# Two-layer transformer step: modulated feed-forward, differential attention and latent attention

A Trainium2 kernel in raw Bass, and a series of changes to it. Each change is traced through the code, then its result is given.

The kernel issues an instruction stream per engine inside one `nc.Block()` and orders the streams with counting semaphores alone. Weight panels are split into `w_hi` and `w_lo` by the scalar and Pool engines, and the tensor engine multiplies them with `h_hi` and `h_lo` in three-term products into the eight banks of `ps`. The `mla` part handles `U = 2 * MLA_HEADS` = 32 units: scores of unit `u` sit in bank `u % 4`, the vector engine's `top(u)` derives the negated maximum `nm`, the scalar engine's `exps(u)` writes `me` and the row sums `rs`, and `scale(u)` writes the normalised `ma`. The transposed weights come back through banks 4 and 5, where `evac_aT(u)` copies them to `maT`. The buffers `nm`, `mx`, `rs` and `me` rotate over three slots by `u % 3`, and counts such as `mnm_ready`, `mexp_done` and `mt_ready` tie each unit's steps together.

## The inputs

The reference program's inputs, by name, type and shape:

~~~text
x_prompt: float32 [1, 128, 1024]
x_sample: float32 [1, 256, 1024]
c: float32 [1, 1024]
cache_diff_k: float32 [1, 1, 128, 8, 2, 64]
cache_diff_v: float32 [1, 1, 128, 8, 128]
cache_mla_ckv: float32 [1, 1, 128, 256]
cache_mla_kpe: float32 [1, 1, 128, 32]
c_ctx: float32 [1024]
w_mod: float32 [2, 1024, 9216]
b_mod: float32 [2, 9216]
norm_g: float32 [2, 3, 1024]
ffn_w_in: float32 [2, 2, 1024, 5632]
ffn_w_out: float32 [2, 2, 2816, 1024]
diff_w_qkv: float32 [1, 1024, 3072]
diff_q_norm: float32 [1, 64]
diff_k_norm: float32 [1, 64]
diff_lambda: float32 [1, 4, 64]
diff_subln: float32 [1, 128]
diff_w_o: float32 [1, 1024, 1024]
mla_w_down: float32 [1, 1024, 1056]
mla_q_a_norm: float32 [1, 768]
mla_kv_a_norm: float32 [1, 256]
mla_w_q_up: float32 [1, 768, 1536]
mla_w_kv_up: float32 [1, 256, 2048]
mla_q_norm: float32 [1, 96]
mla_k_norm: float32 [1, 96]
mla_w_o: float32 [1, 1024, 1024]
~~~

## The kernel

This version passes the check below. Parts that the changes do not touch are left out, as marked.

~~~python
import math
from contextlib import ExitStack
import concourse.bass as bass
from concourse import mybir
import numpy as np
F32 = mybir.dt.float32
F32R = mybir.dt.float32r
ALU = mybir.AluOpType
ACT = mybir.ActivationFunctionType
AX = mybir.AxisListType
D = 1024
FF = 2816
P = 128
KD = D // P
KF = FF // P
T = 384
LAT = slice(0, 256)
CTX = slice(256, 384)
SEGS = ((0, CTX), (1, LAT))
NB = T // P
EPS = 1e-6
DEPTH = 2
DIFF_HEADS, DIFF_HD, DIFF_VD = 8, 64, 128
MLA_HEADS, NOPE, ROPE, MLA_VD = 16, 64, 32, 64
QK = NOPE + ROPE
Q_RANK, KV_RANK = 768, 256
DIFF_SCALE = DIFF_HD ** -0.5
MLA_SCALE = QK ** -0.5
LAM_INIT = 0.8 - 0.6 * math.exp(-0.3 * 0)
ROW = 512
_ORDER = [("in", 0, KF, 16 * P), ("out", 0, 2 * KD, 11 * P), ("qkv", 0, 12, 4 * ROW), ("wo", 0, 4, 16 * P),
# ... lines 32 to 34 left out
PHASE = {}
# ... lines 36 to 39 left out
PANELS = _n
START = 2
H_START = 4
MODS = DEPTH * 9 * KD
FIRST_MODS = 2 * KD
MOD_PLAN = {("in", 0): 4, ("out", 0): 2, ("in", 1): 2, ("out", 1): 4, ("in", 2): 2, ("out", 2): 4}
MODS_OF = {}
# ... lines 47 to 51 left out
def build_step(nc, d, o):
    ctx = ExitStack()
    with ctx:
        def sem(name):
            return ctx.enter_context(nc.semaphore(name))
        def sb(name, shape, dt=F32, where=ctx):
            return where.enter_context(nc.sbuf_tensor(name, shape, dt))
        x = sb("x", [P, KD, T])
        h_hi = sb("h_hi", [P, KD, T], F32R)
        h_lo = sb("h_lo", [P, KD, T], F32R)
        w_raw = sb("w_raw", [P, 2, 16 * P])
        w_hi = sb("w_hi", [P, 2, 16 * P], F32R)
# ... lines 64 to 80 left out
        epsc = sb("epsc", [P, 1])
        nhalf = sb("nhalf", [P, 8])
        ssq = sb("ssq", [P, 32])
        rms = sb("rms", [P, 32])
# ... lines 85 to 114 left out
        with ExitStack() as part:
            v_all = sb("v_all", [P, 4, D], where=part)
            dqT = sb("dqT", [P, DIFF_HEADS, T], where=part)
            dkT = sb("dkT", [P, DIFF_HEADS, 4 * P], where=part)
            with ExitStack() as part2:
                qn = sb("qn", [P, NB, D], where=part2)
                kn = sb("kn", [P, 4, D], where=part2)
                sq3 = sb("sq3", [P, NB, ROW], where=part2)
            with ExitStack() as part2:
# ... lines 124 to 126 left out
                aT = sb("aT", [P, 2, ROW], where=part2)
                oraw = sb("oraw", [P, 2, NB, DIFF_VD], where=part2)
                onrm = sb("onrm", [P, 2, NB, DIFF_VD], where=part2)
                osq = sb("osq", [P, NB, DIFF_VD], where=part2)
                oss = sb("oss", [P, 2, NB], where=part2)
                ovar = sb("ovar", [P, 2, NB], where=part2)
                orin = sb("orin", [P, 2, NB], where=part2)
                otf = sb("otf", [P, 2, T], where=part2)
        early.close()
        with ExitStack() as part:
# ... lines 137 to 153 left out
                ddiag = mqn[:, 0, 0:2 * T]
                kpT = mqn[0:ROPE, 2, 0:T]
                drb = mqn[:, 1, 0:2 * T].rearrange("p (r t) -> p r t", r=2)
                ckvf = sb("ckvf", [P, 2, T], where=part2)
            with ExitStack() as part2:
                mkT = sb("mkT", [P, MLA_HEADS, 4 * P], where=part2)
                msq4 = mkT[:, 12:16, :]
                with ExitStack() as part3:
                    mkn = sb("mkn", [P, 2, 4, 8, QK], where=part3)
                with ExitStack() as part3:
                    me = sb("me", [P, 3, ROW], where=part3)
                    ma = sb("ma", [P, 2, ROW], where=part3)
                    maT = sb("maT", [P, 2, ROW], where=part3)
        ps = ctx.enter_context(nc.psum_tensor("ps", [P, 8, ROW], F32))
        small_in = sem("small_in")
        cond_in = sem("cond_in")
        x_in = sem("x_in")
        params_in = sem("params_in")
        diff_in = sem("diff_in")
        mla_in = sem("mla_in")
        out_done = sem("out_done")
        y_done = sem("y_done")
        w_loaded = [sem(f"w_loaded{i}") for i in range(2)]
        w_hi_done = sem("w_hi_done")
        w_lo_done = sem("w_lo_done")
        panel_used = sem("panel_used")
        wmf_loaded = [sem(f"wmf_loaded{i}") for i in range(FIRST_MODS)]
        wm_loaded = {(ph, q): sem(f"wm_loaded_{ph[0]}{ph[1]}_{q}")
                     for ph, (_, mods) in MODS_OF.items() for q in range(mods)}
        pool_consts = sem("pool_consts")
        dve_consts = sem("dve_consts")
        cond_ready = sem("cond_ready")
        out_ready = sem("out_ready")
        mod_step = sem("mod_step")
        res_step = sem("res_step")
        ss_ready = sem("ss_ready")
        var_ready = sem("var_ready")
        rstd_ready = sem("rstd_ready")
        diag_ready = sem("diag_ready")
        bc_ready = sem("bc_ready")
        h_tmp = sem("h_tmp")
        h_aff = sem("h_aff")
        h_hi_done = sem("h_hi_done")
        h_lo_done = sem("h_lo_done")
        gains = sem("gains")
        silu_done = sem("silu_done")
        prod_ready = sem("prod_ready")
        g_hi_done = sem("g_hi_done")
        g_ready = sem("g_ready")
        lam_step = sem("lam_step")
        lam_exp = sem("lam_exp")
        dve = sem("dve")
        proj_free = sem("proj_free")
        sq_done = sem("sq_done")
        red_done = sem("red_done")
        rms_done = sem("rms_done")
        heads_ready = sem("heads_ready")
        v_done = sem("v_done")
        tr_ready = sem("tr_ready")
        tr_done = sem("tr_done")
        k_out = sem("k_out")
        s_ready = sem("s_ready")
        nm_ready = sem("nm_ready")
        exp_done = sem("exp_done")
        a_done = sem("a_done")
        t_ready = sem("t_ready")
        at_done = sem("at_done")
        pv_ready = sem("pv_ready")
        o_done = sem("o_done")
        osq_done = sem("osq_done")
        on_done = sem("on_done")
        oT_ready = sem("oT_ready")
        oT_f = sem("oT_f")
        oT_hi = sem("oT_hi")
        oT_lo = sem("oT_lo")
        ovar_ready = sem("ovar_ready")
        orin_ready = sem("orin_ready")
        kpw_done = sem("kpw_done")
        dvar_ready = sem("dvar_ready")
# ... lines 233 to 268 left out
        def src_of(name, i):
            arr = d[{"in": "w_in", "out": "w_out", "qkv": "w_qkv", "wo": "w_o", "down": "w_down",
                     "qup": "w_qup", "kvup": "w_kvup"}[name]]
            return arr[i] if name in ("in", "out", "wo") else arr
# ... lines 273 to 275 left out
        RES_BASE = {ph: KD * (n + 1) for n, ph in enumerate(residuals)}
        C_BANK = (0, 1, 2, 6, 7, 3, 6, 7)
        def mdst(t):
            if t < 12:
                return mqT[:, 4 * (t // 3):4 * (t // 3) + 4, (t % 3) * P:(t % 3 + 1) * P]
            g, slot = divmod(t - 12, 4)
            return mkT[0:QK, 4 * g:4 * g + 4, slot * P:(slot + 1) * P]
        def ddst(t):
            if t < 6:
                return dqT[:, 4 * (t // 3):4 * (t // 3) + 4, (t % 3) * P:(t % 3 + 1) * P]
            g, slot = divmod(t - 6, 4)
            return dkT[:, 4 * g:4 * g + 4, slot * P:(slot + 1) * P]
        PIECES = (((0, 0, (0, 1, 2)), (2, 3 * P, (3,))), ((1, 0, (0, 1, 2)),))
        def pieces(u):
            return PIECES[u % 2]
        def exps_upto(u, per):
            return per * (3 * (u // 2) + (2 if u % 2 == 0 else 3))
        def h_val(n, k):
            return H_START + KD * n + k + 1
        block = ctx.enter_context(nc.Block())
        @block.sync
        def _(sp):
# ... lines 298 to 336 left out
            sp.wait_ge(y_done, 16 * (KD // 2))
        @block.gpsimd
        def _(pool):
            nc.gpsimd.memset(ident[:], 0.0).then_inc(pool_consts, 1)
            nc.gpsimd.memset(ones[:], 1.0).then_inc(pool_consts, 1)
            pool.wait_ge(pool_consts, 2)
            nc.gpsimd.affine_select(out=ident[:], in_=ident[:], compare_op=ALU.not_equal, fill=1.0, base=0,
                                    pattern=[[-1, P]], channel_multiplier=1).then_inc(pool_consts, 1)
            def low(n, slot, width):
                pool.wait_ge(w_hi_done, n + 1)
                nc.gpsimd.tensor_tensor(w_lo[:, slot, 0:width], w_raw[:, slot, 0:width],
                                        w_hi[:, slot, 0:width].bitcast(F32), ALU.subtract).then_inc(w_lo_done, 1)
            def norm(n):
                pool.wait_ge(var_ready, n + 1)
                nc.gpsimd.tensor_tensor(rstd[:], var[:], nhalf[:, 0:NB], ALU.pow).then_inc(rstd_ready, 1)
                base, count, width = PHASE[norms[n]]
                low(base + (n > 0), int(n > 0), width)
                with pool.Fori(0, 2) as i:
                    for b in range(4):
                        pool.wait_ge(h_hi_done, i * 4 + (KD * n + b + 1))
                        nc.gpsimd.tensor_tensor(h_lo[:, i * 4 + b, :], hf[:, b, :],
                                                h_hi[:, i * 4 + b, :].bitcast(F32),
                                                ALU.subtract).then_inc(h_lo_done, 1)
                if n == 0:
                    low(1, 1, width)
            def lows(name, i):
                base, count, width = PHASE[name, i]
                with pool.Fori(1, count // 2) as it:
                    for s in range(2):
                        low(base + it * 2 + s, s, width)
            def second_low(name, i):
                base, count, width = PHASE[name, i]
                low(base + 1, 1, width)
            def next_low(name, i):
                base, count, width = PHASE[name, i]
                low(base, 0, width)
            norm(0)
            lows("in", 0)
            next_low("out", 0)
            second_low("out", 0)
            lows("out", 0)
            next_low("qkv", 0)
            norm(1)
            lows("qkv", 0)
            next_low("wo", 0)
            second_low("wo", 0)
            for h in range(DIFF_HEADS + 1):
                if h < DIFF_HEADS:
                    pool.wait_ge(ovar_ready, h + 1)
                    nc.gpsimd.tensor_tensor(orin[:, h % 2, :], ovar[:, h % 2, :], nhalf[:, 0:NB],
                                            ALU.pow).then_inc(orin_ready, 1)
                    pool.wait_ge(orin_ready, h + 1)
                    if h >= 2:
                        pool.wait_ge(oT_ready, h - 1)
                    nc.gpsimd.tensor_tensor(onrm[:, h % 2], oraw[:, h % 2],
                                            orin[:, h % 2, :].unsqueeze(2).to_broadcast([P, NB, DIFF_VD]),
                                            ALU.mult).then_inc(on_done, 1)
                if h >= 1:
                    pool.wait_ge(oT_hi, h)
                    nc.gpsimd.tensor_tensor(h_lo[:, h - 1, :], otf[:, (h - 1) % 2, :],
                                            h_hi[:, h - 1, :].bitcast(F32), ALU.subtract).then_inc(oT_lo, 1)
            lows("wo", 0)
            next_low("in", 1)
            norm(2)
            lows("in", 1)
            next_low("out", 1)
            second_low("out", 1)
            lows("out", 1)
            next_low("in", 2)
            norm(3)
            lows("in", 2)
            next_low("out", 2)
            second_low("out", 2)
            lows("out", 2)
            next_low("down", 0)
            norm(4)
            lows("down", 0)
            next_low("qup", 0)
            pool.wait_ge(dvar_ready, 1)
            nc.gpsimd.tensor_tensor(drin[:].rearrange("p a b -> p (a b)"), dvar[:].rearrange("p a b -> p (a b)"),
                                    nhalf[:, 0:2 * NB], ALU.pow).then_inc(drin_ready, 1)
            second_low("qup", 0)
            for j in range(KD):
                pool.wait_ge(cT_hi, j + 1)
                src = hf[:, j % 4, :] if j < 6 else ckvf[:, j - 6, :]
                nc.gpsimd.tensor_tensor(h_lo[:, j, :], src, h_hi[:, j, :].bitcast(F32),
                                        ALU.subtract).then_inc(cT_lo, 1)
            lows("qup", 0)
            next_low("kvup", 0)
            second_low("kvup", 0)
            next_low("wo", 1)
            second_low("wo", 1)
            lows("wo", 1)
            next_low("in", 3)
# ... lines 431 to 436 left out
        def _(act):
            def high(n, slot, width):
                act.wait_ge(w_loaded[slot], (n - slot) * 8 + 16)
                act.wait_ge(panel_used, n + 1)
                nc.scalar.activation(w_hi[:, slot, 0:width], w_raw[:, slot, 0:width], ACT.Copy).then_inc(w_hi_done, 1)
            def high_of(name, i, k):
                base, count, width = PHASE[name, i]
                high(base + k, k % 2, width)
            def h_high(n):
                if n > 0:
                    high_of(*norms[n], 1)
                with act.Fori(0, 2) as i:
                    for b in range(4):
                        act.wait_ge(h_aff, i * 8 + (2 * KD * n + 2 * b + 2))
                        nc.scalar.activation(h_hi[:, i * 4 + b, :], hf[:, b, :], ACT.Copy).then_inc(h_hi_done, 1)
            def ffn_in(f):
                base, count, width = PHASE["in", f]
                def silu(i, b):
                    act.wait_ge(panel_used, i * 2 + (START + base + b + 1))
                    nc.scalar.activation(sg[:, b, :], ps[:, 2 * b, 0:T], ACT.Silu).then_inc(silu_done, 1)
# ... lines 457 to 475 left out
            def wo(l, after):
                high_of("wo", l, 2)
                high_of("wo", l, 3)
                high_of(*after, 0)
            def diff():
                U = 2 * DIFF_HEADS
                def exps(u):
                    act.wait_ge(nm_ready, u + 1)
                    for j, (qb, at, slots) in enumerate(pieces(u)):
                        cols = slice(at, at + len(slots) * P)
                        for c in range(2):
                            n = 2 * j + c
                            nc.scalar.activation(e[:, u % 3, c, cols], ps[:, 2 * (u % 3) + c, cols], ACT.Exp,
                                                 bias=nm[:, u % 3, n:n + 1], scale=DIFF_SCALE,
                                                 accum_out=rs[:, u % 3, n:n + 1]).then_inc(exp_done, 1)
                act.wait_ge(dve_consts, 1)
                high_of("qkv", 0, 2)
                for c in range(6):
# ... lines 494 to 497 left out
                    else:
# ... lines 499 to 502 left out
                        act.wait_ge(k_out, 16)
                        exps(0)
                    act.wait_ge(panel_used, START + base + 2 * c + 2)
                    if c < 4:
# ... lines 507 to 522 left out
                def evac_aT(u):
                    n = ROW if u % 2 == 0 else T
                    act.wait_ge(t_ready, u + 1)
                    if u >= 2:
                        act.wait_ge(pv_ready, u - 1)
                    nc.scalar.activation(aT[:, u % 2, 0:n], ps[:, 6, 0:n], ACT.Copy).then_inc(at_done, 1)
                def out_squares(u):
                    act.wait_ge(o_done, u + 1)
                    for qb, at, slots in pieces(u):
                        nc.scalar.activation(osq[:, qb, :], oraw[:, (u // 2) % 2, qb, :], ACT.Square,
                                             accum_out=oss[:, (u // 2) % 2, qb:qb + 1]).then_inc(osq_done, 1)
                def out_head(h):
                    act.wait_ge(oT_f, h + 1)
                    nc.scalar.activation(h_hi[:, h, :], otf[:, h % 2, :], ACT.Copy).then_inc(oT_hi, 1)
                exps(1)
                exps(2)
                for u in range(U + 5):
                    if u < U:
                        evac_aT(u)
                    if u + 3 < U:
                        exps(u + 3)
                    if 2 <= u <= U + 1:
                        out_squares(u - 2)
                    if u >= 6 and u % 2 == 0:
                        out_head(u // 2 - 3)
            def mla():
# ... lines 549 to 562 left out
                for j in range(KD):
                    act.wait_ge(cT_f, j + 1)
                    src = hf[:, j % 4, :] if j < 6 else ckvf[:, j - 6, :]
                    nc.scalar.activation(h_hi[:, j, :], src, ACT.Copy).then_inc(cT_hi, 1)
                act.dma_start(o["new_ckvT"].rearrange("k p t -> p k t"), ckvf[:, :, CTX]).then_inc(out_done, 16)
                high_of("qup", 0, 2)
# ... lines 569 to 584 left out
                def evac(t):
                    act.wait_ge(mtr_ready, t + 1)
                    nc.scalar.activation(mdst(t), ps[0:QK, 6 + t % 2, :].rearrange("p (h t) -> p h t", h=4),
                                         ACT.Copy).then_inc(mtr_act, 1)
# ... lines 589 to 593 left out
                def key_squares(half):
                    act.wait_ge(kv_keys, half + 1)
                    if half:
                        act.wait_ge(mred_done, 5)
                    nc.scalar.activation(msq4, ps[:, 2:6, :], ACT.Square).then_inc(msq_done, 1)
                def key_roots(half):
                    act.wait_ge(mred_done, 5 + half)
                    nc.scalar.activation(rms[:, 0:32], ssq[:, 0:32], ACT.Sqrt, bias=epsc[:, 0:1],
                                         scale=1.0 / QK).then_inc(mrms_done, 1)
                values(0)
                key_squares(0)
                high_of("wo", 1, 0)
                key_roots(0)
                values(1)
                key_squares(1)
                evac(0)
                evac(1)
                key_roots(1)
                for t in range(2, 20):
                    evac(t)
                high_of("wo", 1, 1)
                U = 2 * MLA_HEADS
                def exps(u):
                    act.wait_ge(mnm_ready, u + 1)
                    for j, (qb, at, slots) in enumerate(pieces(u)):
                        cols = slice(at, at + len(slots) * P)
                        nc.scalar.activation(me[:, u % 3, cols], ps[:, u % 4, cols], ACT.Exp,
                                             bias=nm[:, u % 3, j:j + 1], scale=MLA_SCALE,
                                             accum_out=rs[:, u % 3, j:j + 1]).then_inc(mexp_done, 1)
                def evac_aT(u):
                    n = ROW if u % 2 == 0 else T
                    act.wait_ge(mt_ready, u + 1)
                    if u >= 2:
                        act.wait_ge(mpv_ready, u - 1)
                    nc.scalar.activation(maT[:, u % 2, 0:n], ps[:, 4 + u % 2, 0:n], ACT.Copy).then_inc(mat_done, 1)
                exps(0)
                exps(1)
                for t in range(20, 28, 2):
                    evac(t)
                for u in range(U):
                    evac_aT(u)
                    if u + 2 < U:
                        exps(u + 2)
            for dst, name in ((bmod, "b_mod"), (norm_g, "norm_g")):
                act.dma_start(dst[:], d[name]).then_inc(small_in, 16)
            for dst, name in ((ropes, "ropes"), (gq, "gq"), (gm, "gm"), (subg, "subg"), (gdown, "gdown"),
                              (lamp, "lamp"), (kpw, "kpw")):
                act.dma_start(dst[:], d[name]).then_inc(params_in, 16)
            act.wait_ge(cond_in, 16)
            nc.scalar.activation(cond[:], cond[:], ACT.Silu).then_inc(cond_ready, 1)
            high_of("in", 0, 0)
            h_high(0)
            high_of("in", 0, 1)
            ffn_in(0)
            ffn_out(0, ("qkv", 0))
            act.wait_ge(panel_used, START + PHASE["qkv", 0][0])
            act.wait_ge(mod_step, 2 * MODS_OF["in", 1][0])
            act.dma_start(kn[:, 0, :], d["cache_k"]).then_inc(diff_in, 16)
            act.dma_start(v_all[:, 0, :], d["cache_v"]).then_inc(diff_in, 16)
            h_high(1)
            diff()
            wo(0, ("in", 1))
            h_high(2)
            ffn_in(1)
            ffn_out(1, ("in", 2))
            h_high(3)
            ffn_in(2)
            ffn_out(2, ("down", 0))
            act.wait_ge(panel_used, START + PHASE["down", 0][0])
            act.dma_start(cck[:], d["cache_ckv"]).then_inc(mla_in, 16)
            act.dma_start(kpe[:, 0, :], d["cache_kpe"]).then_inc(mla_in, 16)
            h_high(4)
            mla()
            wo(1, ("in", 3))
            h_high(5)
            ffn_in(3)
            ffn_out(3, None)
        @block.vector
        def _(v):
            nc.vector.memset(epsc[:], EPS).then_inc(dve_consts, 1)
            nc.vector.memset(nhalf[:], -0.5).then_inc(dve_consts, 1)
            v.sem_inc(panel_used, START)
            v.sem_inc(prod_ready, START)
# ... lines 677 to 693 left out
            def mod_ring(ph, i, part, parts):
                first_mod, mods = MODS_OF.get(ph, (0, 0))
                for q in range(part * mods // parts, (part + 1) * mods // parts):
                    mod_chunk(i * mods + (first_mod + q), wm[:, q, :], (wm_loaded[ph, q], i * 16 + 16))
            def norm(n, layer, part):
                shift, scale = 72 * layer + 24 * part, 72 * layer + 24 * part + 8
                def invert():
                    v.wait_ge(ss_ready, n + 1)
                    nc.vector.tensor_scalar(var[:], ps[:, 7, 0:NB], 1.0 / D, EPS, ALU.mult,
                                            ALU.add).then_inc(var_ready, 1)
                    v.wait_ge(rstd_ready, n + 1)
                    for b in range(NB):
                        nc.vector.tensor_scalar(diag[:, b, :], ident[:], rstd[:, b:b + 1], None,
                                                ALU.mult).then_inc(diag_ready, 1)
                def one_plus_scale(ks):
                    nc.vector.scalar_tensor_tensor(gmul[:, ks], modc[:, scale + ks.start:scale + ks.stop, :], 1.0,
                                                   norm_g[:, 3 * layer + part, ks], ALU.add,
                                                   ALU.mult).then_inc(gains, 1)
                def chunk(i, b):
                    v.wait_ge(h_lo_done, i * 4 + (KD * n + b + 1))
                    nc.vector.tensor_tensor(hf[:, b, :], x[:, i * 4 + b, :], ps[:, 6, 0:T],
                                            ALU.mult).then_inc(h_tmp, 1)
                    v.wait_ge(h_tmp, i * 4 + (KD * n + b + 1))
                    for s, seg in SEGS:
                        nc.vector.tensor_scalar(hf[:, b, seg], hf[:, b, seg], gmul[:, bass.ds(i * 4 + b, 1), s],
                                                modc[:, bass.ds(i * 4 + (shift + b), 1), s], ALU.mult,
                                                ALU.add).then_inc(h_aff, 1)
                if n == 0:
                    invert()
                    v.wait_ge(cond_ready, 1)
                    v.wait_ge(small_in, 32)
                    for k in range(KD):
                        for s, q in enumerate((KD + k, k)):
                            mod_chunk(q, wm_first[:, q, :], (wmf_loaded[q], 16), before=2 * k + s)
                        v.wait_ge(mod_step, 4 * k + 4)
                        for q in (KD + k, k):
                            nc.vector.tensor_tensor(modc[:, q, :], modc[:, q, :], bmod[:, q, :],
                                                    ALU.add).then_inc(gains, 1)
                        v.wait_ge(gains, 3 * k + 2)
                        one_plus_scale(slice(k, k + 1))
                        v.wait_ge(gains, 3 * k + 3)
                        if k == 0:
                            v.wait_ge(bc_ready, 1)
                        chunk(k // 4, k % 4)
                    return
                v.wait_ge(mod_step, 2 * (scale + 8))
                nc.vector.tensor_tensor(modc[:, shift:scale + 8, :], modc[:, shift:scale + 8, :],
                                        bmod[:, shift:scale + 8, :], ALU.add).then_inc(gains, 1)
                v.wait_ge(gains, gain_count["norm", n] - 1)
                one_plus_scale(slice(0, KD))
                invert()
                v.wait_ge(gains, gain_count["norm", n])
                v.wait_ge(bc_ready, n + 1)
                with v.Fori(0, 2) as i:
                    for b in range(4):
                        chunk(i, b)
# ... lines 750 to 790 left out
            def ffn_in(f):
                base = PHASE["in", f][0]
                with v.Fori(0, KF // 2) as i:
                    for b in range(2):
# ... lines 795 to 803 left out
                        nc.vector.tensor_tensor(g_lo[:, i * 2 + b, :], prod[:, b, :],
                                                g_hi[:, i * 2 + b, :].bitcast(F32), ALU.subtract).then_inc(g_ready, 1)
            count = [0]
            def step(ins):
                count[0] += 1
                ins.then_inc(dve, 1)
                v.wait_ge(dve, count[0])
# ... lines 811 to 824 left out
            def diff():
# ... lines 826 to 857 left out
                U = 2 * DIFF_HEADS
                def top(u):
                    v.wait_ge(s_ready, u + 1)
                    for j, (qb, at, slots) in enumerate(pieces(u)):
                        ins = nc.vector.tensor_reduce(mx[:, u % 3, 2 * j:2 * j + 2],
                                                      ps[:, 2 * (u % 3):2 * (u % 3) + 2, at:at + len(slots) * P],
                                                      AX.X, ALU.max)
                    n = 2 * len(pieces(u))
                    step(ins)
                    nc.vector.tensor_scalar(nm[:, u % 3, 0:n], mx[:, u % 3, 0:n], -DIFF_SCALE, None,
                                            ALU.mult).then_inc(nm_ready, 1)
# ... lines 869 to 888 left out
                def out_copy(u):
                    h = u // 2
                    v.wait_ge(pv_ready, u + 1)
                    if h >= 2:
                        v.wait_ge(on_done, h - 1)
                    dst, n = (oraw[:, h % 2, 0::2, :], 2) if u % 2 == 0 else (oraw[:, h % 2, 1:2, :], 1)
                    nc.vector.tensor_copy(dst, ps[:, 7, 0:n * P].rearrange("p (b t) -> p b t", b=n)
# ... lines 896 to 898 left out
                top(1)
                top(2)
                for u in range(U + 4):
                    if u < U:
# ... lines 903 to 905 left out
                    if u >= 4 and u % 2 == 0:
                        h = u // 2 - 2
                        v.wait_ge(osq_done, 3 * h + 3)
                        nc.vector.tensor_scalar(ovar[:, h % 2, :], oss[:, h % 2, :], 1.0 / DIFF_VD, EPS, ALU.mult,
                                                ALU.add).then_inc(ovar_ready, 1)
                    if u + 3 < U:
                        top(u + 3)
                    if u >= 5 and u % 2 == 1:
                        h = (u - 5) // 2
                        v.wait_ge(oT_ready, h + 1)
                        if h >= 2:
                            v.wait_ge(oT_lo, h - 1)
                        nc.vector.tensor_scalar(otf[:, h % 2, :], ps[:, 6, 0:T], subg[:, 0:1],
                                                1.0 - LAM_INIT, ALU.mult, ALU.mult).then_inc(oT_f, 1)
            def square_latent(n):
# ... lines 921 to 928 left out
            def mla():
                v.wait_ge(mla_in, 32)
                nc.vector.tensor_copy(cck_hi[:], cck[:]).then_inc(cck_step, 1)
                v.wait_ge(cck_step, 1)
                nc.vector.tensor_tensor(cck_lo[:], cck[:], cck_hi[:].bitcast(F32), ALU.subtract).then_inc(cck_step, 1)
                v.wait_ge(kpe_prod, 1)
                nc.vector.tensor_copy(kpT, ps[0:ROPE, 6, 0:T]).then_inc(kpT_ready, 1)
# ... lines 936 to 953 left out
                step(nc.vector.tensor_tensor(kpg[:], kpe[:],
                                             gm[:, 1, NOPE:QK].unsqueeze(1).to_broadcast([P, 4, ROPE]), ALU.mult))
                for b in range(2):
                    rope(kpg[:, 1 + b:2 + b, :], 1, 8, 64, b)
# ... lines 958 to 966 left out
                for c in range(4):
# ... lines 968 to 974 left out
                    for b in range(NB):
                        t4 = mqn[:, b, c * T:(c + 1) * T].rearrange("p (g e) -> p g e", g=4)
                        ins = nc.vector.tensor_tensor(t4, ps[:, b0 + b, 0:T].rearrange("p (g e) -> p g e", g=4),
                                                      rinv[:, 4 * b:4 * b + 4].unsqueeze(2).to_broadcast([P, 4, QK]),
                                                      ALU.mult)
                        if b < 2:
# ... lines 981 to 983 left out
                    for b in range(NB):
                        t4 = mqn[:, b, c * T:(c + 1) * T].rearrange("p (g e) -> p g e", g=4)
                        step(nc.vector.tensor_tensor(t4, t4, gm[:, 0, :].unsqueeze(1).to_broadcast([P, 4, QK]),
                                                     ALU.mult))
                        if b < 2:
                            rope(t4[:, :, NOPE:QK], 4, 8, 64, b)
                    v.sem_inc(mheads, 1)
                for half in range(2):
# ... lines 992 to 994 left out
                    s4 = ssq[:, 0:32].rearrange("p (b g) -> p b g", b=4)
                    nc.vector.tensor_tensor(s4, s4, kpss[:].unsqueeze(2).to_broadcast([P, 4, 8]),
                                            ALU.add).then_inc(mred_done, 1)
                    v.wait_ge(mrms_done, 5 + half)
# ... lines 999 to 1002 left out
                    for b in range(4):
                        ins = nc.vector.tensor_tensor(mkn[:, half, b, :, 0:NOPE],
                                                      ps[:, 2 + b, :].rearrange("p (g e) -> p g e", g=8),
                                                      r4[:, b, :].unsqueeze(2).to_broadcast([P, 8, NOPE]), ALU.mult)
                    ins.then_inc(kbank_free, 1)
                    for b in range(4):
                        nc.vector.tensor_tensor(mkn[:, half, b, :, NOPE:QK],
                                                kpg[:, b, :].unsqueeze(1).to_broadcast([P, 8, ROPE]),
                                                r4[:, b, :].unsqueeze(2).to_broadcast([P, 8, ROPE]), ALU.mult)
                    v.wait_ge(kbank_free, half + 1)
                    for b in range(4):
                        ins = nc.vector.tensor_tensor(mkn[:, half, b, :, 0:NOPE], mkn[:, half, b, :, 0:NOPE],
                                                      gm[:, 1, 0:NOPE].unsqueeze(1).to_broadcast([P, 8, NOPE]),
                                                      ALU.mult)
                    step(ins)
                    v.sem_inc(mkheads, 1)
                U = 2 * MLA_HEADS
                def top(u):
                    v.wait_ge(ms_ready, u + 1)
                    for j, (qb, at, slots) in enumerate(pieces(u)):
                        ins = nc.vector.tensor_reduce(mx[:, u % 3, j:j + 1], ps[:, u % 4, at:at + len(slots) * P],
                                                      AX.X, ALU.max)
                    n = len(pieces(u))
                    step(ins)
                    nc.vector.tensor_scalar(nm[:, u % 3, 0:n], mx[:, u % 3, 0:n], -MLA_SCALE, None,
                                            ALU.mult).then_inc(mnm_ready, 1)
                top(0)
                top(1)
                for t in range(21, 28, 2):
                    v.wait_ge(mtr_ready, t + 1)
                    nc.vector.tensor_copy(mdst(t), ps[0:QK, 7, :].rearrange("p (h t) -> p h t", h=4)
                                          ).then_inc(mtr_dve, 1)
                def scale(u):
                    n = len(pieces(u))
                    v.wait_ge(mexp_done, exps_upto(u, 1))
                    step(nc.vector.reciprocal(ri[:, u % 3, 0:n], rs[:, u % 3, 0:n]))
                    if u >= 2:
                        v.wait_ge(mt_ready, u - 1)
                    for j, (qb, at, slots) in enumerate(pieces(u)):
                        cols = slice(at, at + len(slots) * P)
                        ins = nc.vector.tensor_scalar(ma[:, u % 2, cols], me[:, u % 3, cols],
                                                      ri[:, u % 3, j:j + 1], None, ALU.mult)
                    ins.then_inc(ma_done, 1)
                for u in range(U + 2):
                    if u < U:
                        scale(u)
                    if u + 2 < U:
                        top(u + 2)
                    if u >= 5 and u % 4 == 1:
                        pr = u // 4 - 1
                        bank = 6 + pr % 2
                        v.wait_ge(mpv_ready, 4 * pr + 4)
                        nc.vector.tensor_copy(h_hi[:, pr, :], ps[:, bank, 0:T]).then_inc(mo_hi, 1)
                        v.wait_ge(mo_hi, pr + 1)
                        nc.vector.tensor_tensor(h_lo[:, pr, :], ps[:, bank, 0:T],
                                                h_hi[:, pr, :].bitcast(F32), ALU.subtract).then_inc(mo_lo, 1)
            v.wait_ge(x_in, 16)
            squares_all = wm[:].rearrange("p a b -> p (a b)")[:, 0:KD * T].rearrange("p (k t) -> p k t", k=KD)
            nc.vector.tensor_tensor(squares_all, x[:], x[:], ALU.mult).then_inc(res_step, 4 * KD - 1)
            v.wait_ge(res_step, 4 * START + 4 * KD - 1)
            nc.vector.tensor_reduce(sqacc[:], squares_all.rearrange("p k t -> p t k"), AX.X,
                                    ALU.add).then_inc(res_step, 1)
            norm(0, 0, 0)
            v.wait_ge(params_in, 112)
            nc.vector.tensor_tensor(lamt[:], lamp[:, 0::2, :], lamp[:, 1::2, :], ALU.mult).then_inc(lam_step, 1)
            v.wait_ge(lam_step, 1)
            nc.vector.tensor_reduce(lams[:], lamt[:], AX.X, ALU.add).then_inc(lam_step, 1)
            nc.vector.tensor_copy(kpw_hi[:], kpw[:]).then_inc(kpw_done, 1)
            v.wait_ge(kpw_done, 1)
            nc.vector.tensor_tensor(kpw_lo[:], kpw[:], kpw_hi[:].bitcast(F32), ALU.subtract).then_inc(kpw_done, 1)
            ffn_in(0)
            residual(0, 0, 0, 0.5)
            norm(1, 0, 1)
            diff()
            residual(1, 0, 1, 1.0)
            norm(2, 0, 2)
            ffn_in(1)
            residual(2, 0, 2, 0.5)
            norm(3, 1, 0)
            ffn_in(2)
            residual(3, 1, 0, 0.5)
# ... lines 1084 to 1090 left out
        def _(pe):
            def mm3(out, l_hi, l_lo, r_hi, r_lo, first, last):
                nc.tensor.matmul(out, l_hi, r_hi, start=first, stop=False)
                nc.tensor.matmul(out, l_hi, r_lo, start=False, stop=False)
                return nc.tensor.matmul(out, l_lo, r_hi, start=False, stop=last)
            def norm(n):
                pe.wait_ge(res_step, 4 * (START + KD * (n + 1)))
                for b in range(NB):
                    mm = nc.tensor.matmul(ps[:, 7, b:b + 1], sqacc[:, b * P:(b + 1) * P], ones[:, 0:1],
                                          start=True, stop=True)
                mm.then_inc(ss_ready, 1)
                for b in range(NB):
                    pe.wait_ge(diag_ready, NB * n + b + 1)
                    mm = nc.tensor.matmul(ps[:, 6, b * P:(b + 1) * P], ones[:], diag[:, b, :], start=True,
                                          stop=True)
                mm.then_inc(bc_ready, 1)
            def w_tile(slot, t, n=P):
                return w_hi[:, slot, t * n:(t + 1) * n], w_lo[:, slot, t * n:(t + 1) * n]
            def ffn_in(f, n):
                base = PHASE["in", f][0]
                with pe.Fori(0, KF // 2) as i:
                    for b in range(2):
                        pe.wait_ge(w_lo_done, i * 2 + (base + b + 1))
                        pe.wait_ge(prod_ready, i * 2 + (KF * f + b + 1))
                        for k in range(KD):
                            if b == 0:
                                pe.wait_ge(h_lo_done, h_val(n, k))
                            for half in range(2):
                                mm = mm3(ps[:, 2 * b + half, 0:T], *w_tile(b, KD * half + k), h_hi[:, k, :],
                                         h_lo[:, k, :], k == 0, k == KD - 1)
                        mm.then_inc(panel_used, 1)
            def ffn_out(f):
# ... lines 1123 to 1136 left out
            def wo(layer, parts, before=None):
                base = PHASE["wo", layer][0]
                rb = RES_BASE["wo", layer]
                for i in range(2):
                    for pn in range(2):
                        pe.wait_ge(w_lo_done, i * 2 + (base + pn + 1))
                        pe.wait_ge(res_step, i * 16 + (4 * (rb + 2 * pn - 1) + 2))
                        if pn == 0:
                            for k in range(KD):
# ... lines 1146 to 1149 left out
                                for b in range(2):
                                    mm = mm3(ps[:, 4 + b, 0:T], *w_tile(pn, KD * b + k), h_hi[:, k, :],
                                             h_lo[:, k, :], k == 0, k == KD - 1)
                            mm.then_inc(panel_used, 1)
                        else:
                            for b in range(2):
                                for k in range(KD):
                                    mm = mm3(ps[:, 2 + b, 0:T], *w_tile(pn, KD * b + k), h_hi[:, k, :],
                                             h_lo[:, k, :], k == 0, k == KD - 1)
                                mm.then_inc(out_ready if b == 0 else panel_used, 1)
            def project(s, kh, per, width, hk, banks, first, last, waits=None):
                for kk in range(per):
                    if waits is not None:
                        pe.wait_ge(waits[0], waits[1] + kh * per + kk)
                    for blk in range(NB):
                        k = hk + kh * per + kk
                        mm = mm3(ps[:, banks + blk, 0:width], h_hi[:, k, blk * P:(blk + 1) * P],
                                 h_lo[:, k, blk * P:(blk + 1) * P], *w_tile(s, kk, width),
                                 first and kk == 0, last and kk == per - 1)
                return mm
            def diff():
                base = PHASE["qkv", 0][0]
                def half(i, c, kh):
                    pe.wait_ge(w_lo_done, i * 4 + (base + 2 * c + kh + 1))
                    project(kh, kh, 4, ROW, 0, 3 * c, kh == 0, kh == 1,
                            (h_lo_done, h_val(1, 0)) if c == 0 else None).then_inc(panel_used, 1)
                def free(i, c):
                    pe.wait_ge(proj_free, i * 2 + (c + 1))
# ... lines 1178 to 1199 left out
                U = 2 * DIFF_HEADS
# ... lines 1201 to 1231 left out
                def out_turn(h):
                    pe.wait_ge(on_done, h + 1)
                    for b in range(NB):
                        mm = nc.tensor.transpose(ps[:, 6, b * P:(b + 1) * P], onrm[:, h % 2, b, :], ident[:])
                    mm.then_inc(oT_ready, 1)
                free(2, 1)
                half(2, 1, 0)
# ... lines 1239 to 1264 left out
            def mla():
# ... lines 1266 to 1318 left out
                def evacuated(t):
                    if t < 20:
                        return mtr_act, t + 1
                    return (mtr_dve, (t - 20) // 2 + 1) if t % 2 else (mtr_act, 20 + (t - 20) // 2 + 1)
# ... lines 1323 to 1338 left out
                V_BANKS, K_BANKS = (6, 7, 0, 1), (2, 3, 4, 5)
# ... lines 1340 to 1360 left out
                U = 2 * MLA_HEADS
# ... lines 1362 to 1441 left out
def kernel(x_prompt, x_sample, c, cache_diff_k, cache_diff_v, cache_mla_ckv, cache_mla_kpe, c_ctx,
# ... lines 1443 to 1447 left out
    A = np.asarray
    def every(a, *shape):
        return np.broadcast_to(A(a).reshape((1,) + shape), (P,) + shape)
# ... lines 1451 to 1483 left out
    d = {k: nc.dram_tensor("in_" + k, a.shape, F32, kind="ExternalInput").ap() for k, a in arrays.items()}
    o = {k: nc.dram_tensor("out_" + k, s, F32, kind="ExternalOutput").ap() for k, s in outs.items()}
# ... lines 1486 to 1493 left out
~~~

## The check

Each version is built for the chip and then run in the instruction-level simulator with its race detector on. The run must end, and the outputs must be finite and agree with the reference within bounds. A version can fail by a data race (a PSUM bank conflict among them), a semaphore race, a deadlock, NaN or inf, wrong values, a read of memory that it has not written, or a refusal by the build. The simulator fills memory that was never written with NaN and refuses most reads of bytes that still belong to an earlier tile.

## Change 1, to the kernel above

This one passes the check and is taken as given; a later change starts from it.

~~~diff
--- before.py
+++ after.py
@@ -380,21 +380,19 @@
             lows("qkv", 0)
             next_low("wo", 0)
             second_low("wo", 0)
-            for h in range(DIFF_HEADS + 1):
-                if h < DIFF_HEADS:
-                    pool.wait_ge(ovar_ready, h + 1)
-                    nc.gpsimd.tensor_tensor(orin[:, h % 2, :], ovar[:, h % 2, :], nhalf[:, 0:NB],
-                                            ALU.pow).then_inc(orin_ready, 1)
-                    pool.wait_ge(orin_ready, h + 1)
-                    if h >= 2:
-                        pool.wait_ge(oT_ready, h - 1)
-                    nc.gpsimd.tensor_tensor(onrm[:, h % 2], oraw[:, h % 2],
-                                            orin[:, h % 2, :].unsqueeze(2).to_broadcast([P, NB, DIFF_VD]),
-                                            ALU.mult).then_inc(on_done, 1)
-                if h >= 1:
-                    pool.wait_ge(oT_hi, h)
-                    nc.gpsimd.tensor_tensor(h_lo[:, h - 1, :], otf[:, (h - 1) % 2, :],
-                                            h_hi[:, h - 1, :].bitcast(F32), ALU.subtract).then_inc(oT_lo, 1)
+            for h in range(DIFF_HEADS):
+                pool.wait_ge(ovar_ready, h + 1)
+                nc.gpsimd.tensor_tensor(orin[:, h % 2, :], ovar[:, h % 2, :], nhalf[:, 0:NB],
+                                        ALU.pow).then_inc(orin_ready, 1)
+                pool.wait_ge(orin_ready, h + 1)
+                if h >= 2:
+                    pool.wait_ge(oT_ready, h - 1)
+                nc.gpsimd.tensor_tensor(onrm[:, h % 2], oraw[:, h % 2],
+                                        orin[:, h % 2, :].unsqueeze(2).to_broadcast([P, NB, DIFF_VD]),
+                                        ALU.mult).then_inc(on_done, 1)
+                pool.wait_ge(oT_hi, h + 1)
+                nc.gpsimd.tensor_tensor(h_lo[:, h, :], otf[:, h % 2, :], h_hi[:, h, :].bitcast(F32),
+                                        ALU.subtract).then_inc(oT_lo, 1)
             lows("wo", 0)
             next_low("in", 1)
             norm(2)
@@ -1043,11 +1041,12 @@
                         ins = nc.vector.tensor_scalar(ma[:, u % 2, cols], me[:, u % 3, cols],
                                                       ri[:, u % 3, j:j + 1], None, ALU.mult)
                     ins.then_inc(ma_done, 1)
+                top(2)
                 for u in range(U + 2):
                     if u < U:
                         scale(u)
-                    if u + 2 < U:
-                        top(u + 2)
+                    if u + 3 < U:
+                        top(u + 3)
                     if u >= 5 and u % 4 == 1:
                         pr = u // 4 - 1
                         bank = 6 + pr % 2
~~~

## Change 2, to the kernel above

~~~diff
--- before.py
+++ after.py
@@ -1043,6 +1043,7 @@
                         ins = nc.vector.tensor_scalar(ma[:, u % 2, cols], me[:, u % 3, cols],
                                                       ri[:, u % 3, j:j + 1], None, ALU.mult)
                     ins.then_inc(ma_done, 1)
+                top(2)
                 for u in range(U + 2):
                     if u < U:
                         scale(u)
~~~

The change adds a call `top(2)` ahead of the vector engine's main `mla` loop and leaves the call `top(u + 2)` inside that loop as it was. Two things are to be checked: whether each value of `mnm_ready` that `exps` awaits stands for the matching unit's `nm`, and whether `ps`, `mx` and `nm` are free of other users whenever `top` touches them.

Before the loop the vector engine runs `top(0)`, `top(1)` and the added `top(2)`, and each call adds 1 to `mnm_ready`, giving 3. At `u` = 0 the loop's `top(u + 2)` is `top(2)` again and gives 4. `exps(3)` waits for 4, so the repeated `top(2)` releases it while `nm[:, 0, :]` need not hold unit 3's values. The counts no longer match the units.

The second place breaks sooner. `exps(2)` waits for `mnm_ready` at 3, which the first `top(2)` sets. The `evac_aT(0)` ahead of it waits for `mt_ready` at 1, which stands for the output of `scale(0)`. The repeated `top(2)` is issued after `scale(0)` and waits only for `ms_ready` at 3, already met.

So its two reduces and both pieces of `exps(2)` read `ps[:, 2, ...]` on all 128 partitions with no wait between them. The Trainium skill's page "PSUM — Partial Sum Buffer" says that two engines' simultaneous reads of one bank and quadrant collide. `exps(2)` precedes `exps(3)`, so this race is met first.

Verdict: it fails with a data race.

Result: the version failed with a data race.

~~~text
PsumBankConflict: PSUM bank conflict (core 0): Activation READ(ps) and the earlier DVE READ(ps) both use PSUM bank 2, partitions 0-31, and nothing orders them: the earlier instruction is DVE instruction #1190 and engine Activation is only synchronized with DVE instructions through #1188. Two engines may not access one 2048-byte PSUM bank within the same 32-partition quadrant at the same time, reads included and whether or not their bytes overlap (here partitions 0-127 on DVE and 0-127 on Activation): the bank is one single-ported RAM per partition and the hardware does not arbitrate. On trn2 the NEFF runs to completion and NRT reports TRAINIUM_NC_ERROR_TYPE_PSUM_COLLISION (NRT_EXEC_COMPLETED_WITH_ERR, code 1004), a colliding read can return corrupted data and a colliding Activation or DVE write is mostly dropped; measured for every pairing of a PE write, an Activation read or write and a DVE read or write in one block, clean across quadrants and across banks. Order the two with a semaphore wait, or put them on different banks. (neuron-cc's scheduler fences such pairs, in a pass concourse does not run; Tile serializes the accesses to each PSUM bank.)
[cut]
~~~

## Change 3, on top of change 1

~~~diff
--- before.py
+++ after.py
@@ -628,10 +628,11 @@
                 exps(1)
                 for t in range(20, 28, 2):
                     evac(t)
+                exps(2)
                 for u in range(U):
                     evac_aT(u)
-                    if u + 2 < U:
-                        exps(u + 2)
+                    if u + 3 < U:
+                        exps(u + 3)
             for dst, name in ((bmod, "b_mod"), (norm_g, "norm_g")):
                 act.dma_start(dst[:], d[name]).then_inc(small_in, 16)
             for dst, name in ((ropes, "ropes"), (gq, "gq"), (gm, "gm"), (subg, "subg"), (gdown, "gdown"),
~~~

The change makes the scalar engine in `mla` issue `exps(2)` before its main loop and then `exps(u + 3)` after `evac_aT(u)`, one unit earlier than before. Two things are to be checked: whether `scale(u)` has finished reading `me` and `rs` in slot `u % 3` before `exps(u + 3)` overwrites them, and whether every wait on `mnm_ready` and `mt_ready` can be met in the new order.

`exps(u + 3)` waits for `mnm_ready` at `u + 4`. The increments come from `top(0)`, `top(1)`, `top(2)` and then the loop's `top(u + 3)`, so that value is set by `top(u + 3)`, which follows `scale(u)` on a queue that is strict FIFO by the Trainium skill's page "PSUM — Partial Sum Buffer". `evac_aT(u)`, just ahead, also waits for `mt_ready` at `u + 1`, the transpose of the `ma` that `scale(u)` made from `me` and `rs`. Slot `u % 3` is free, and `exps(2)` is the first unit in slot 2.

For the waits, `exps(2)` needs 3, supplied by `top(2)`, which precedes `scale(0)`. Inside the loop `evac_aT(u + 1)` now stands behind `exps(u + 3)`, hence behind `top(u + 3)`. In the version it starts from, the vector engine already runs `top(u + 3)` before `scale(u + 1)`, whose `ma` must exist before `mt_ready` reaches `u + 2`. So the only new precedence is `exps(u + 3)` itself ahead of `evac_aT(u + 1)`, and `exps` has no other wait. `scale(u + 1)` needs `exps(u + 1)`, issued earlier, and from `u` = 1 on `mt_ready` at `u`, which `evac_aT(u - 1)`, also issued earlier, awaits too. The last pair is `top(31)` and `exps(31)` at `u` = 28, with count 32.

Verdict: it passes the check.

Result: the version passed the check.

## Change 4, on top of change 3

~~~diff
--- before.py
+++ after.py
@@ -1046,8 +1046,8 @@
                 for u in range(U + 2):
                     if u < U:
                         scale(u)
-                    if u + 3 < U:
-                        top(u + 3)
+                    if u + 2 < U:
+                        top(u + 2)
                     if u >= 5 and u % 4 == 1:
                         pr = u // 4 - 1
                         bank = 6 + pr % 2
~~~

The change makes the vector engine's main `mla` loop call `top(u + 2)` in place of `top(u + 3)`, keeping the `top(2)` before the loop and the scalar engine's `exps(u + 3)`. Two things are to be checked: whether `top` never rewrites a slot of `nm` that `exps` may be reading, and whether `mnm_ready` at `u + 1` means that unit `u`'s `nm` is written.

`top(2)` ahead of the loop brings `mnm_ready` to 3 and releases `exps(2)`, which the scalar engine issues before its own loop. `exps(2)` reads `nm[:, 2, ...]` and both pieces of bank 2, `ps[:, 2, 0:384]` and `ps[:, 2, 384:512]`. At `u` = 0 the vector engine runs `scale(0)` and then `top(u + 2)`, which is `top(2)` again. `scale(0)` waits for `mexp_done` at `exps_upto(0, 1)` = 2, the two increments of `exps(0)`. The second `top(2)` waits for `ms_ready` at 3, already met.

No wait on that path covers `exps(2)`, whose increments take `mexp_done` from 3 to 5. The repeated reduce can read bank 2 while the scalar engine still reads it, and reads by two engines collide under the Trainium skill's page "PSUM — Partial Sum Buffer". The rewrite of `nm[:, 2, ...]` comes only after that reduce.

The second place is broken as well: the repeat raises the count to 4, so `exps(3)` may start before `top(3)` has written `nm[:, 0, ...]`. That needs the repeat to have finished, so the bank conflict is met first.

Verdict: it fails with a data race.

Result: the version failed with a data race.

~~~text
PsumBankConflict: PSUM bank conflict (core 0): DVE READ(ps) and the earlier Activation READ(ps) both use PSUM bank 2, partitions 0-31, and nothing orders them: the earlier instruction is Activation instruction #434 and engine DVE is only synchronized with Activation instructions through #431. Two engines may not access one 2048-byte PSUM bank within the same 32-partition quadrant at the same time, reads included and whether or not their bytes overlap (here partitions 0-127 on Activation and 0-127 on DVE): the bank is one single-ported RAM per partition and the hardware does not arbitrate. On trn2 the NEFF runs to completion and NRT reports TRAINIUM_NC_ERROR_TYPE_PSUM_COLLISION (NRT_EXEC_COMPLETED_WITH_ERR, code 1004), a colliding read can return corrupted data and a colliding Activation or DVE write is mostly dropped; measured for every pairing of a PE write, an Activation read or write and a DVE read or write in one block, clean across quadrants and across banks. Order the two with a semaphore wait, or put them on different banks. (neuron-cc's scheduler fences such pairs, in a pass concourse does not run; Tile serializes the accesses to each PSUM bank.)
[cut]
~~~
